# A change to a kernel

A Trainium2 kernel in Tile. Each change is traced through the code before it is run; then its result is given, and at the end why.

## The inputs

From the reference program:

~~~python
D_MODEL = 1024
BATCH = 1
SEQ = 256
DEPTH = 2
GRID_W = 64
CTX_LEN = 256
CHUNK = 64
GLA_HEADS = 4
GLA_DK = 64
GLA_DV = 128
GLA_GATE_RANK = 16
GLA_GATE_TAU = 16.0
ATT_Q_HEADS = 8
ATT_KV_HEADS = 2
ATT_HEAD_DIM = 64
ATT_GROUP = ATT_Q_HEADS // ATT_KV_HEADS
ROPE_AXIS_DIM = ATT_HEAD_DIM // 2
ROPE_THETA = 10000.0
Q_BLOCK = 128
HGRN_HEADS = 8
HGRN_DF = 128
HGRN_DV = D_MODEL // HGRN_HEADS
D_FF = ((8 * D_MODEL + 3 * 256 - 1) // (3 * 256)) * 256
EVEN_SIZES = (GLA_HEADS * GLA_DK, GLA_HEADS * GLA_DK, GLA_HEADS * GLA_DV, GLA_HEADS * GLA_DV, 2 * GLA_GATE_RANK,
              ATT_Q_HEADS * ATT_HEAD_DIM, ATT_KV_HEADS * ATT_HEAD_DIM, ATT_KV_HEADS * ATT_HEAD_DIM)
ODD_SIZES = (HGRN_HEADS * HGRN_DF,) * 3 + (HGRN_HEADS * HGRN_DV,) * 2
EVEN_MIX = GLA_HEADS * GLA_DV + ATT_Q_HEADS * ATT_HEAD_DIM
ODD_MIX = HGRN_HEADS * HGRN_DV
N_HEADS = 16
N_KV_HEADS = 4
HEAD_DIM = D_MODEL // N_HEADS
GROUP = N_HEADS // N_KV_HEADS
ROT_DIM = HEAD_DIM // 4
TOP_K = 2
def setup_inputs(seed=0):
    out = dict(first_inputs(seed))
    for name, value in second_inputs(seed + 1).items():
        if name != "x":
            out[name + "_2"] = value
    return out
def setup_inputs(seed=0):
    import zlib
    import numpy as np
    out = dict(_drawn_inputs(seed))
    spreads = {}
    factors = {'gla_b_gate': 4.051,
     'gla_out_norm': 10.73,
     'att_q_norm': 8.0,
     'att_k_norm': 8.0,
     'hgrn_lower_bounds': 7.287,
     'hgrn_out_norm': 14.629,
     'sinks_2': 8.0,
     'norm_post_mix': 3.277,
     'norm_pre_ffn': 2.768,
     'norm_post_ffn': 3.286}
    for name, (base, spread) in spreads.items():
        noise = np.random.default_rng([zlib.crc32(name.encode()), seed]).standard_normal(out[name].shape)
        drawn = base * np.exp(spread * noise) if base else spread * noise
        out[name] = jnp.asarray(drawn.astype(out[name].dtype))
    for name, factor in factors.items():
        out[name] = (out[name] * factor).astype(out[name].dtype)
    return out
~~~

## The kernel

This version passes the check below. Parts that the changes do not touch are left out, as marked.

~~~python
# ... lines 1 to 6 stand in the diff
from concourse import bass_utils, mybir
F32 = mybir.dt.float32
F32R = mybir.dt.float32r
BF16 = mybir.dt.bfloat16
I32 = mybir.dt.int32
AF = mybir.ActivationFunctionType
ALU = mybir.AluOpType
AX = mybir.AxisListType
PSUM = bass.MemoryType.PSUM
P = 128
D = 1024
KC = D // P
T = 256
FF = 2816
# ... lines 21 to 28 left out
MORE = 3
# ... lines 30 to 61 left out
def weave(*gens):
    live = list(gens)
    while live:
        for g in list(live):
            try:
                next(g)
            except StopIteration:
                live.remove(g)
class Weights:
# ... lines 71 to 78 left out
    def extend(self, pool, n):
        self.more, self.base = pool, self.ring
        self.ring += n
# ... lines 82 to 85 left out
    def add(self, key, src, pieces=None, raw=False, shape=None):
        _, kc, n = shape or src.shape
# ... lines 88 to 90 left out
        self.specs.append((key, src, kc, n))
# ... lines 92 to 94 left out
    def by_rows(self, key, src, shape=None):
        _, kc, n = shape or src.shape
        st = max(1, self.piece // n)
        if shape is None and kc * n > UNIT:
            m = UNIT // n
            for a in range(0, kc, m):
                self.by_rows(key, src[:, a:min(a + m, kc), :])
            return
        self.add(key, src, [(a, min(a + st, kc), 0, n) for a in range(0, kc, st)], shape=shape)
    def by_cols(self, key, src):
        _, kc, n = src.shape
        st = max(128, self.piece // kc // 128 * 128)
        m = UNIT // kc
        for c in range(0, n, m):
            w = min(m, n - c)
            self.add(key, src[:, :, c:c + w], [(0, kc, a, min(a + st, w)) for a in range(0, w, st)])
    def by_cols2(self, key, src, key2, src2):
        m = UNIT // src.shape[1]
        for c in range(0, src.shape[2], m):
            a = len(self.pieces)
            w = min(m, src.shape[2] - c)
            self.by_cols(key, src[:, :, c:c + w])
# ... lines 117 to 124 left out
    def _load(self, upto):
        nc = self.k.nc
        while self.loaded < len(self.specs) and self.loaded <= upto and self.loaded - self.done < self.ring:
            key, src, kc, n = self.specs[self.loaded]
# ... lines 129 to 168 left out
    def next(self, key, n=None):
        i = self.at
        while key[0] != "mod" and self.specs[self.pieces[i][0]][0][0] == "mod":
            self.k.mod_tile(*self.specs[self.pieces[i][0]][0][1:])
            i = self.at
        if i:
            s, _, raw = self.pieces[i - 1]
# ... lines 176 to 179 left out
        assert self.specs[s][0] == key, (self.specs[s][0], key)
# ... lines 181 to 183 left out
    def count(self, kn):
        i = self.at
        while kn > 0:
            k0, k1, _, _ = self.pieces[i][1]
# ... lines 188 to 190 left out
    def take(self, key, m):
        return [self.next(key, self.look + 1 - j) for j in range(m)]
class Kern:
    def __init__(self, tc, I, out, dbg=None):
        self.tc, self.nc, self.I, self.out, self.dbg = tc, tc.nc, I, out, dbg or {}
# ... lines 196 to 210 left out
    def rsqrt(self, x, n, scale, eps, pool):
# ... lines 212 to 222 left out
        for _ in range(3):
# ... lines 224 to 230 left out
    def lin_nat(self, *a, **k):
        for _ in self.g_nat(*a, **k):
            pass
    def g_nat(self, xs, tiles, key, nb, evac, tail=0):
# ... lines 235 to 243 left out
        for b in range(nb):
            ps = None
            k = 0
            while k < kn:
                if tail and b == nb - 1 and self.W.count(kn - k) <= tail:
                    break
                p = self.W.next(key)
                n = p[1][3] - p[1][2]
                ps = ps or [self.ps() for _ in tiles]
                for j, t in enumerate(tiles):
                    k2 = mms(j, t, p, k)
                k = k2
                yield
            if k < kn:
                held = self.W.take(key, self.W.count(kn - k))
                n = held[0][1][3] - held[0][1][2]
                ps = ps or [self.ps() for _ in tiles]
            for j, t in enumerate(tiles):
                if k < kn:
# ... lines 263 to 265 left out
                    if j == len(tiles) - 1:
                        self.W.prime()
                evac(b, j, ps[j][:, :n], n)
                yield
    def lin_T(self, *a, **k):
        for _ in self.g_T(*a, **k):
            pass
    def g_T(self, xs, t0, n, key, nb, evac, halves=False):
        hi, lo = xs
        cb = 0
        while cb < nb:
            (wh, wl), (k0, k1, n0, n1) = self.W.next(key)
            for c in range(0, n1 - n0, P):
# ... lines 279 to 282 left out
                    for kk in range(k1):
                        self.mm3(ps[:m, a:a + st], (wh[:, kk, c:c + m], wl[:, kk, c:c + m]),
                                 (hi[:, kk, t0 + a:t0 + a + st], lo[:, kk, t0 + a:t0 + a + st]), kk == 0, kk == k1 - 1)
                evac(cb, ps[:m, :n])
                cb += 1
                yield
    def rows3(self, ap, c0, n, r0=0, kc=KC):
        return ap[r0:r0 + kc * P, c0:c0 + n].rearrange("(k p) n -> p k n", p=P)
    def cut(self, n, st=512):
        return [(a, min(st, n - a)) for a in range(0, n, st)]
    def plan_mod(self, l, b0, b1):
        for b in range(b0, b1):
            for r in range(0, KC, 4):
                self.W.add(("mod", l, b), self.rows3(self.I["mod_w"][l], 512 * b, 512, r * P, 4), raw=True)
# ... lines 297 to 310 stand in the diff
                    for g in range(2)]
        return src
    def setup(self, const, tmp):
        nc, I = self.nc, self.I
        base = const.tile([P, NBASE], F32, name="base")
        nc.scalar.dma_start(base, I["k_base"])
        self.ident = base[:, IDENT:IDENT + P]
        self.lvl = [base[:, LVL + P * a:LVL + P * (a + 1)] for a in range(7)]
        self.sel = base[:, SEL:SEL + 2]
        va = tmp.tile([P, P], F32, name="va")
        vb = tmp.tile([P, P], F32, name="vb")
        vc = tmp.tile([P, P], F32, name="vc")
        nc.scalar.dma_start(vb[96:98, :], I["gla_b_gate"][0, 0].rearrange("(a b) -> a b", b=P))
        nc.scalar.dma_start(vb[98:100, :], I["gla_b_gate"][0, 1].rearrange("(a b) -> a b", b=P))
# ... lines 325 to 327 left out
        names = ("norm_pre_mix", "norm_pre_ffn", "norm_post_mix", "norm_post_ffn",
                 "ln_mix_g_2", "ln_mix_b_2", "ln_ffn_g_2", "ln_ffn_b_2")
        for a, n in enumerate(names):
            nc.gpsimd.dma_start(va[16 * a:16 * a + 16, :], I[n].rearrange("l (a b) -> (l a) b", b=P))
        nc.gpsimd.dma_start(vc[0:32, :], I["hgrn_lower_bounds"].rearrange("d l (a b) -> (d l a) b", b=P))
        cols = const.tile([P, 3, P], F32, name="cols")
        for a, (v, r) in enumerate(((vb, 116), (va, 128), (vc, 32))):
# ... lines 335 to 339 left out
        self.col = {n: cols[:, 1, 16 * a:16 * a + 16].rearrange("p (l a) -> p l a", l=2) for a, n in enumerate(names)}
        self.c_lb = cols[:, 2, 0:32].rearrange("p (d l a) -> p d l a", d=2, l=2)
        eps = const.tile([P, 2], F32, name="eps")
# ... lines 343 to 345 left out
        sT = const.tile([P, 8, 32], F32, name="sT")
# ... lines 347 to 349 left out
        self.mcol = [const.tile([P, 48, 2], F32, name=f"mcol{l}") for l in range(2)]
    def mod_tile(self, l, b):
        nc = self.nc
        ps = self.ps("t")
        for r in range(2):
            (w, _), _ = self.W.next(("mod", l, b))
            for q in range(4):
                nc.tensor.matmul(ps[32 * q:32 * q + 32, :], self.sT[:, 4 * r + q, :], w[:, q, :], start=r == 0, stop=r == 1)
        rt = self.rows.tile([P, 512], F32, tag="modrow", name="rt")
        nc.scalar.copy(rt, ps)
        p2 = self.ps("t")
        for c in range(4):
            nc.tensor.matmul(p2[:, 2 * c:2 * c + 2], rt[:, c * P:(c + 1) * P], self.sel, start=True, stop=True)
        nc.vector.tensor_tensor(self.mcol[l][:, 4 * b:4 * b + 4, :], p2[:, 0:8].rearrange("p (a r) -> p a r", r=2),
                                self.c_modb[:, l, 4 * b:4 * b + 4].unsqueeze(2).to_broadcast([P, 4, 2]), op=ALU.add)
    def scale_col(self, l, vec, gain, pool, name, one):
        t = pool.tile([P, 8, 2], F32, name=name)
        g = self.col[gain][:, l, :].unsqueeze(2).to_broadcast([P, 8, 2])
        m = self.mcol[l][:, vec * 8:vec * 8 + 8, :]
        self.nc.vector.scalar_tensor_tensor(t, m, 1.0 if one else 0.0, g, op0=ALU.add, op1=ALU.mult)
        return t
    def bcast_row(self, dst, cols):
        nc = self.nc
        for h in range(2):
            ps = self.ps("t")
            for c in range(4):
                nc.tensor.matmul(ps[:, c * P:(c + 1) * P], cols[:, 4 * h + c:4 * h + c + 1].to_broadcast([P, P]),
                                 self.ident, start=True, stop=True)
            nc.scalar.copy(dst[:, h * 512:(h + 1) * 512], ps)
    def to_hT(self, xn, hT, t0, nch):
        nc = self.nc
        for c2 in range(0, nch, 2):
            ps = self.ps("t")
            for c in range(2):
                for t in range(2):
                    nc.tensor.transpose(ps[:, (2 * c + t) * P:(2 * c + t + 1) * P],
                                        xn[:, t, (c2 + c) * P:(c2 + c + 1) * P], self.ident)
# ... lines 387 to 393 left out
    def rsqrt1(self, x, scale, e, tag):
# ... lines 395 to 402 left out
        for _ in range(3):
# ... lines 404 to 406 left out
    def rms_T(self, x, xn, hT, t0, A, B):
        nc, w = self.nc, self.work
        ss = w.tile([P, 1], F32, tag="ss", name="ss", bufs=4)
        nc.scalar.activation(xn, x, AF.Square, accum_out=ss)
        y = self.rsqrt1(ss, 1.0 / D, 1e-6, "n")
        nc.vector.tensor_scalar(xn[:, :512], x[:, :512], y, None, op0=ALU.mult)
        nc.scalar.activation(xn[:, 512:], x[:, 512:], AF.Copy, scale=y)
        self.tile_T(xn, hT, t0, A, B)
    def tile_T(self, xn, hT, t0, A, B):
        nc = self.nc
        for g in range(2):
            ps = self.ps("t")
            for c in range(4):
                nc.tensor.transpose(ps[:, c * P:(c + 1) * P], xn[:, (4 * g + c) * P:(4 * g + c + 1) * P], self.ident)
# ... lines 421 to 427 left out
    def post_half(self, pool, o, src, g, h, early):
# ... lines 429 to 435 left out
        if h == 0:
            e = w.tile([P, 1], F32, tag="phe", name="phe", bufs=4)
            nc.vector.tensor_scalar(e, ss, 1.0 / D, 1e-6, op0=ALU.mult, op1=ALU.add)
            early.append(e)
    def post_end(self, x, o, early):
        y = self.rsqrt1(early[2], 1.0 / D, early[1], "p")
# ... lines 442 to 444 left out
    def ffn(self, key, hT, ntok, parts, pool, ev, tail=0, halves=0):
        nc = self.nc
        nt = ntok // P
        mx = max(nf for _, nf in parts)
        for pi, (f0, nf) in enumerate(parts):
            hi = pool.tile([P, mx, ntok], F32R, tag="ffhi", name="ffhi")
            lo = pool.tile([P, mx, ntok], F32R, tag="fflo", name="fflo")
            for f in range(nf):
# ... lines 453 to 460 left out
                self.lin_T(hT, 0, ntok, key + "g", 1, ev_g, hv)
                self.lin_T(hT, 0, ntok, key + "u", 1, ev_u, hv)
            self.lin_nat((hi[:, :nf, :], lo[:, :nf, :]), list(range(nt)), key + "d", 2,
                         lambda b, j, ps, n: ev(pi, b, j, ps), tail if pi == len(parts) - 1 else 0)
# ... lines 465 to 490 left out
    def recur(self, pool, G, hpp, K, Q, f, q0, Sd, So):
# ... lines 492 to 497 left out
        while h <= P:
# ... lines 499 to 501 left out
            ps = [self.ps(self.rtag) for _ in range(hpp)]
# ... lines 503 to 533 left out
            yield
# ... lines 535 to 538 left out
    def diag_scores(self, G, hpp, NB, Sd, terms, scale):
        nc = self.nc
        ps = [self.ps(self.rtag) for _ in range(hpp)]
        for g in range(G):
            for b in range(NB):
                for e in range(hpp):
                    tt = terms(e, g, b)
                    for i, (a, r) in enumerate(tt):
# ... lines 547 to 571 left out
    def readout(self, G, hpp, s, Sd, So, Q, q0, st, v, h0, gsil, gt0):
# ... lines 573 to 575 left out
        ps = [self.ps(self.rtag) for _ in range(hpp)]
        b0 = (s * T - q0) // P
        for g in range(G):
            for it in range(2):
                for e in range(hpp):
# ... lines 581 to 583 left out
                    qi = (b0 + it) * P
# ... lines 585 to 588 left out
                    for jt in range(2):
                        nc.tensor.matmul(out, (Sd if jt == it else So)[:, e, g, b0 + jt, :], v[:, 2 * s + jt, c:c + P],
                                         start=jt == 0 and st is None, stop=jt == 1)
        ss = self.work.tile([P, 2 * NH], F32, tag="ssh", name="ssh")
        junk = self.work.tile([P, D], BF16, tag="junk", name="junk", bufs=1)
# ... lines 594 to 618 left out
        nc.scalar.activation(p[:, :n], ps, AF.Exp, bias=nb, scale=scale, accum_out=sm)
        if sink is not None:
            se = w.tile([P, 1], F32, tag="se", name="se", bufs=4)
            nc.scalar.activation(se, sink, AF.Exp, bias=nb)
            nc.vector.tensor_tensor(sm, sm, se, op=ALU.add)
        ri = w.tile([P, 1], F32, tag="ri", name="ri", bufs=4)
        nc.vector.reciprocal(ri, sm)
        nc.vector.tensor_scalar(p[:, :n], p[:, :n], ri, None, op0=ALU.mult)
        pt = self.ps("t")
        for c in range(n // P):
            nc.tensor.transpose(pt[:, c * P:(c + 1) * P], p[:, c * P:(c + 1) * P], self.ident)
        nc.scalar.copy(PT[:, :n // P, slot, :], pt[:, :n].rearrange("p (c t) -> p c t", t=P))
    def plan_even(self):
# ... lines 632 to 640 stand in the diff
            self.W.by_rows("eo", self.rows3(w, c0, 512, 0, 4))
            self.W.by_rows("eo", self.pair_rows(w, c0, 512, 512), shape=(P, 4, 512))
    def bload(self, pool, ap, n, name, eng=None):
        t = pool.tile([P, n], F32, name=name)
        (eng or self.nc.gpsimd).dma_start(t, bass.AP(tensor=ap.tensor, offset=ap.offset, ap=[[0, P], [1, n]]))
        return t
    def even_mixer(self, hT, mixT_of, xp, B2, B3):
        nc, I, tc = self.nc, self.I, self.tc
        v = nc.vector
        with ExitStack() as st:
            keep = st.enter_context(tc.tile_pool(name="ekeep", bufs=1))
            gon = self.bload(keep, I["gla_out_norm"], P, "gon")
            gqk = keep.tile([P, 640], F32, name="gqk")
# ... lines 654 to 657 left out
            rope = keep.tile([P, 2, 64], F32, name="rope")
            nc.gpsimd.dma_start(rope, I["k_rope"].rearrange("(t p) n -> p t n", p=P))
            vv = B2[:, :2048].rearrange("p (a b) -> p a b", a=4)
            gs = B2[:, 2048:].rearrange("p (a b) -> p a b", a=4)
            fg = B3[:, :2048].rearrange("p (a d b) -> p a d b", a=2, d=2)
            qr = B3[:, 2048:3072].rearrange("p (a b) -> p a b", a=2)
            kr = B3[:, 3072:].rearrange("p (a b) -> p a b", a=2)
            with tc.tile_pool(name="gtmp", bufs=2) as gt:
# ... lines 666 to 671 left out
                def ev_qk(c, ps):
                    if c < 2:
                        nc.scalar.activation(qr[:, c, :], ps, AF.Copy, scale=0.125)
                    else:
                        nc.scalar.copy(kr[:, c - 2, :], ps)
                self.lin_T(hT, 0, 512, "eqk", 4, ev_qk)
                for c in range(4):
# ... lines 679 to 689 left out
                    nc.scalar.activation(fg[:, pr, 1 - d, :], m, AF.Exp, scale=1.0 / 16.0)
            att = st.enter_context(tc.tile_pool(name="att", bufs=1))
            gp = st.enter_context(tc.tile_pool(name="gla", bufs=1))
            qk = att.tile([P, 4, 640], F32, tag="qk", name="qk")
            av = att.tile([P, 4, P], F32, name="av")
            self.lin_nat(hT, range(4), "eaq", 1, lambda b, j, ps, n: self.pair_copy(qk[:, j, :512], ps))
            def ev_kv(b, j, ps, n):
                nc.scalar.copy(qk[:, j, 512:640], ps[:, :P])
                nc.scalar.copy(av[:, j, :], ps[:, P:])
            self.lin_nat(hT, range(4), "ekv", 1, ev_kv)
            g_att = self.even_att(att, qk, av, gqk, rope, mixT_of)
            next(g_att)
            self.lin_nat(hT, range(4), "ev", 1, lambda b, j, ps, n: nc.scalar.copy(vv[:, j, :], ps))
            def ev_og(b, j, ps, n):
                nc.scalar.activation(gs[:, j, :], ps, AF.Silu)
                g = gs[:, j, :].rearrange("p (a b) -> p a b", b=P)
# ... lines 706 to 712 stand in the diff
        for pr in range(2):
            qk = xp.tile([P, 2, 1, 2, 512], F32, tag="xl", name="glaQK")
            Q, K = qk[:, 0], qk[:, 1]
            f = fg[:, pr:pr + 1]
            q1, k1 = qr[:, pr, :], kr[:, pr, :]
            v.tensor_tensor(Q[:, 0], f[:, 0], q1.unsqueeze(1).to_broadcast([P, 2, 512]), op=ALU.mult)
            nc.scalar.copy(K[:, 0], k1.unsqueeze(1).to_broadcast([P, 2, 512]))
            S = xp.tile([P, 2, 2, 1, 4, P], F32, tag="xc", name="glaS")
            Sd, So = S[:, 0], S[:, 1]
            self.diag_scores(1, 2, 4, Sd, lambda e, g, b: [(k1[e * 64:e * 64 + 64, b * P:(b + 1) * P],
                                                            q1[e * 64:e * 64 + 64, b * P:(b + 1) * P])], 2.0)
            yield
            yield from self.recur(gp, 1, 2, K, Q, f, 0, Sd, So)
            sta = self.ctx_state(gp, 1, 2, K, vv, 2 * pr)
            yield
            for s in range(2):
                self.readout(1, 2, s, Sd, So, Q, 0, sta if s else None, vv, 2 * pr, gs, 2 * s)
                c = 2 * pr
                self.to_hT(gs[:, 2 * s:2 * s + 2, c * P:(c + 2) * P], (mixT[0][:, c:c + 2], mixT[1][:, c:c + 2]), s * T, 2)
                yield
    def pair_copy(self, dst, ps):
        self.nc.scalar.copy(dst.rearrange("p (j g d) -> p g j d", g=2, d=64), ps.rearrange("p (g j d) -> p g j d", g=2, d=64))
    def even_att(self, att, qk, av, gqk, rope, mixT_of):
# ... lines 736 to 738 left out
        for t in range(4):
# ... lines 740 to 747 left out
            xp = qk[:, t, :]
            if t >= 2:
                xx = xp.rearrange("p (h i r) -> p h i r", r=2, i=32)
# ... lines 751 to 761 left out
            for j in range(4):
                nc.tensor.transpose(ps[:, j * P:(j + 1) * P], xp[:, j * P:(j + 1) * P], self.ident)
            nc.scalar.copy(qT[:, :, t * P:(t + 1) * P], ps.rearrange("p (j t) -> p j t", t=P))
            ps = self.ps("t")
            nc.tensor.transpose(ps[:, :P], xp[:, 512:640], self.ident)
            v.tensor_copy(kT[:, t * P:(t + 1) * P], ps[:, :P])
        yield
        mixT = mixT_of()
        yield mixT
        for t in range(4):
# ... lines 772 to 774 left out
            for j in range(4):
# ... lines 776 to 780 left out
                yield
# ... lines 782 to 786 left out
            hi = mixT[0][:, 4:8, t * P:(t + 1) * P]
            nc.scalar.copy(hi, pv)
            v.tensor_tensor(mixT[1][:, 4:8, t * P:(t + 1) * P], pv, hi, op=ALU.subtract)
            yield
    def plan_odd(self):
        w = self.I["odd_w_in"][0]
        for b in range(2):
            self.W.by_rows("oi", self.rows3(w, 3072 + 512 * b, 512))
        for b in range(2):
            self.W.by_rows("og", self.rows3(w, 4096 + 512 * b, 512))
        for b in range(4):
            for k, a in (("oq", 0), ("of", 1024), ("ob", 2048)):
                self.W.by_cols(k, self.rows3(w, a + 256 * b, 256))
    def odd_mixer(self, hT, mixT_of, B0, B1, out):
        nc, I, tc = self.nc, self.I, self.tc
        v = nc.vector
        with ExitStack() as st:
            keep = st.enter_context(tc.tile_pool(name="okeep", bufs=1))
            hon = self.bload(keep, I["hgrn_out_norm"], P, "hon")
            lb = keep.tile([P, 2, 2, 8], F32, name="lb")
# ... lines 807 to 810 left out
            vv = B0.rearrange("p (a b) -> p a b", a=4)
            gs = B1[:, :2048].rearrange("p (a b) -> p a b", a=2)
            K = B1[:, 2048:].rearrange("p (g d t) -> p g d t", g=2, d=2)
            self.lin_nat(hT, range(4), "oi", 2, lambda b, j, ps, n: nc.scalar.copy(vv[:, j, b * 512:(b + 1) * 512], ps))
            def ev_og(b, j, ps, n):
                g = gs[:, j, b * 512:(b + 1) * 512]
# ... lines 817 to 820 left out
            def project(r):
                q = keep.tile([P, 2, T], F32, tag="fq", name="fq", bufs=2)
                f = keep.tile([P, 2, 2, 512], F32, tag="ff", name="ff", bufs=2)
                r += [q, f]
                yield from self.g_T(hT, T, T, "oq", 2, lambda c, ps: nc.scalar.activation(q[:, c, :], ps, AF.Silu))
                for d, k in ((0, "of"), (1, "ob")):
                    yield from self.g_T(hT, 0, 512, k, 2, lambda c, ps: nc.scalar.activation(f[:, c, 1 - d, :], ps, AF.Tanh, scale=0.5))
            def recurrence(h0, q, f):
                Q = keep.tile([P, 2, 2, T], F32, tag="oQ", name="oQ")
                for g in range(2):
                    for d in range(2):
                        v.tensor_scalar(f[:, g, 1 - d, :], f[:, g, 1 - d, :], lb[:, 1, d, h0 + g:h0 + g + 1],
                                        lb[:, 0, d, h0 + g:h0 + g + 1], op0=ALU.mult, op1=ALU.add)
                        v.tensor_scalar(K[:, g, d, :], f[:, g, 1 - d, :], -1.0, 1.0, op0=ALU.mult, op1=ALU.add)
                    v.tensor_tensor(Q[:, g], f[:, g, :, T:], q[:, g, :].unsqueeze(1).to_broadcast([P, 2, T]), op=ALU.mult)
                Sd = keep.tile([P, 1, 2, 2, P], F32, tag="oSd", name="oSd")
                So = keep.tile([P, 1, 2, 2, P], F32, tag="oSo", name="oSo")
                self.diag_scores(2, 1, 2, Sd, lambda e, g, b: [(K[:, g, d, T + b * P:T + (b + 1) * P],
                                                                q[:, g, b * P:(b + 1) * P]) for d in range(2)], 1.0)
                yield
                yield from self.recur(keep, 2, 1, K, Q, f, T, Sd, So)
                sta = self.ctx_state(keep, 2, 1, K, vv, h0)
                yield
                self.readout(2, 1, 1, Sd, So, Q, T, sta, vv, h0, gs, 0)
            self.rtag = "sc"
# ... lines 846 to 859 stand in the diff
    def run(self, start="", stop=""):
        nc, tc, I = self.nc, self.tc, self.I
        with ExitStack() as es:
            const = es.enter_context(tc.tile_pool(name="const", bufs=1))
            self.work = es.enter_context(tc.tile_pool(name="work", bufs=2))
            wp = es.enter_context(tc.tile_pool(name="wring", bufs=RING, side="right"))
            sp = es.enter_context(tc.tile_pool(name="wsplit", bufs=SPLIT, side="right"))
            xp = es.enter_context(tc.tile_pool(name="xres", bufs=1))
            self.pp = {t: es.enter_context(tc.tile_pool(name="ps" + t, bufs=b, space=PSUM))
                       for t, b in (("mm", 4), ("t", 2), ("sc", 2))}
            self.W = W = Weights(self, RING, SPLIT - 1, wp, sp)
            f0 = [(0, 8), (8, 7), (15, 7)]
            f1 = [(0, 22)]
# ... lines 873 to 880 stand in the diff
            self.plan_second(0)
            self.plan_second(1)
            self.plan_moe()
            self.plan_ple(1)
            W.prefetch()
            with tc.tile_pool(name="stmp", bufs=1) as tmp:
                self.setup(const, tmp)
            def load_x():
                xc, xl = (xp.tile([P, 2, D], F32, tag=n, name=n) for n in ("xc", "xl"))
                nc.scalar.dma_start(xc, I["ctx"][0].rearrange("(t p) d -> p t d", p=P))
                nc.scalar.dma_start(xl, I["x"][0].rearrange("(t p) d -> p t d", p=P))
                return [xc[:, 0], xc[:, 1], xl[:, 0], xl[:, 1]]
            first = es.enter_context(ExitStack())
            hp = first.enter_context(tc.tile_pool(name="hp", bufs=1))
# ... lines 895 to 899 left out
            def rms4(j, x, xn, hT, A, l, vec):
                self.rms_T(x[j], xn[:, j, :], hT, j * P, A[:, :, seg[j]], self.mcol[l][:, 8 * vec:8 * vec + 8, seg[j]])
            x = load_x()
            with tc.tile_pool(name="rows", bufs=1) as self.rows:
                for b in range(4):
                    self.mod_tile(0, b)
                A1 = self.scale_col(0, 1, "norm_pre_mix", const, "A1_0", True)
                hT = new_hT(0)
                xn = big(2).rearrange("p (a b) -> p a b", a=4)
                for j in range(4):
                    rms4(j, x, xn, hT, A1, 0, 0)
                mixT = self.even_mixer(hT, lambda: new_hT(0), xp, big(2), big(3))
            if "mixT" in self.dbg:
                self.dump("mixT", mixT[0].bitcast(F32)); self.dump("mixTl", mixT[1].bitcast(F32))
# ... lines 914 to 916 left out
            g2 = self.scale_col(0, 2, "norm_post_mix", const, "g2_0", False)
            g5 = self.scale_col(0, 5, "norm_post_ffn", const, "g5_0", False)
            A2 = self.scale_col(0, 4, "norm_pre_ffn", const, "A2_0", True)
            with tc.tile_pool(name="l0g", bufs=1) as gp:
                with tc.tile_pool(name="l0o", bufs=1) as op:
                    og = op.tile([P, 4, D], F32, name="og")
                    xn = og
                    G = [op.tile([P, D], F32, name=f"G{r}") for r in range(2)]
                    for r in range(2):
                        self.bcast_row(G[r], g2[:, :, r])
                    hT = new_hT(2)
                    early = [[] for _ in range(4)]
                    def ev_o(b, j, ps, n):
                        self.post_half(op, og[:, j, :], ps, G[seg[j]], b, early[j])
                        if b == 1:
                            self.post_end(x[j], og[:, j, :], early[j])
                            rms4(j, x, xn, hT, A2, 0, 3)
                    self.lin_nat(mixT, range(4), "eo", 2, ev_o, SPLIT)
# ... lines 935 to 937 left out
                G5 = [gp.tile([P, D], F32, name=f"G5{r}") for r in range(2)]
                for r in range(2):
                    self.bcast_row(G5[r], g5[:, :, r])
                with tc.tile_pool(name="ffn0", bufs=1) as fp, tc.tile_pool(name="rows", bufs=1) as self.rows:
                    o4 = big(0).rearrange("p (a b) -> p a b", a=4)
                    early = [[] for _ in range(4)]
                    nxt = []
                    def ev0(pi, b, j, ps):
# ... lines 946 to 952 left out
                        if not nxt:
                            nxt.append(self.scale_col(1, 1, "norm_pre_mix", const, "A1_1", True))
                            nxt.append(big(1).rearrange("p (a b) -> p a b", a=4))
                            nxt.append(new_hT(2))
                        self.post_half(fp, o4[:, j, :], o, G5[seg[j]], b, early[j])
                        if b == 1:
                            self.post_end(x[j], o4[:, j, :], early[j])
                            rms4(j, x, nxt[1], nxt[2], nxt[0], 1, 0)
                    self.ffn("f0", hT, 512, f0, fp, ev0, SPLIT, 2)
                    hT = nxt[2]
            for j, n in ((0, "x_ctx0"), (2, "x_lat0")):
                for t in range(2):
                    self.dump(n, x[j + t], lambda d: d[:, t, :])
            if stop == "l0":
                return
            x = x[2:]
            g2 = self.scale_col(1, 2, "norm_post_mix", const, "g2_1", False)
            g5 = self.scale_col(1, 5, "norm_post_ffn", const, "g5_1", False)
            A2 = self.scale_col(1, 4, "norm_pre_ffn", const, "A2_1", True)
            o2 = xp.tile([P, 2, D], F32, tag="xc", name="o2")
            post = []
            def out1(mixT):
                early = [[] for _ in range(2)]
                def ev_o(b, j, ps, n):
                    if not post:
                        post.append(es.enter_context(tc.tile_pool(name="hq", bufs=1, side="right")))
                        post.append(first.enter_context(tc.tile_pool(name="l1", bufs=1)))
                        G = post[1].tile([P, D], F32, name="G")
                        self.bcast_row(G, g2[:, :, 0])
                        hq = post[0]
                        post.extend((G, self.pair_q(hq, 0), post[1].tile([P, 2, D], F32, name="xn")))
                    _, l1, G, hT, xn = post
                    self.post_half(l1, o2[:, j, :], ps, G, b, early[j])
                    if b == 1:
                        self.post_end(x[j], o2[:, j, :], early[j])
                        self.rms_T(x[j], xn[:, j, :], hT, j * P, A2[:, :, 0], self.mcol[1][:, 24:32, 0])
                return self.g_nat(mixT, range(2), "oo", 2, ev_o, SPLIT)
            g_out = self.odd_mixer(hT, lambda: new_hT(2, T), big(0), big(1), out1)
            for _ in g_out:
                pass
            hq, hT = post[0], post[3]
            for t in range(2):
                self.dump("xmix_lat1", x[t], lambda d: d[:, t, :])
            first.close()
            with tc.tile_pool(name="ffn1", bufs=1) as fp:
                G = fp.tile([P, D], F32, name="G")
                self.bcast_row(G, g5[:, :, 0])
                early = [[] for _ in range(2)]
                nxt = []
                def ev1(pi, b, j, ps):
                    if not nxt:
                        nxt.append(self.pair_q(hq, 2))
                    self.post_half(fp, o2[:, j, :], ps, G, b, early[j])
                    if b == 1:
                        self.post_end(x[j], o2[:, j, :], early[j])
                        for g in range(2):
                            self.half_T(x[j], g, nxt[0], j * P)
                self.ffn("f1", hT, T, f1, fp, ev1, SPLIT)
            for t in range(2):
                self.dump("x_lat1", x[t], lambda d: d[:, t, :])
            if stop == "l1":
                return
            self.second(es, x, nxt[0], hq, xp, stop)
    @staticmethod
    def pair_q(hq, i):
        return tuple(hq.tile([P, 8, T], F32R, tag=f"q{i + j}", name=f"q{j}") for j in range(2))
    def plan_second(self, i):
        I, W = self.I, self.W
        for b in range(3):
            W.by_rows(f"qkv{i}", self.rows3(I["w_qkv_2"][i], 512 * b, 512))
        for c0 in (0, 512):
            for r0 in (0, 512):
                W.by_rows(f"wo{i}", self.pair_rows(I["w_o_2"][i], c0, 512, r0), shape=(P, 4, 512))
        if i == 0:
            self.plan_ffn("f2", I["w_ffn_gate_2"][0], I["w_ffn_up_2"][0], I["w_ffn_down_2"][0], [(0, 14), (14, 14)])
            self.plan_ple(i)
    def plan_ple(self, i):
        I, W = self.I, self.W
        for h in range(2):
            W.by_rows(f"pp{i}", self.rows3(I["w_ple_proj_2"][i], 512 * h, 512, kc=2))
        for h in range(2):
            W.by_rows(f"pg{i}", self.rows3(I["w_ple_gate_2"][i], 512 * h, 512))
    def rope2_tables(self, pool):
        nc, v = self.nc, self.nc.vector
        I = self.I
# ... lines 1038 to 1053 left out
        for j, (turn, add) in enumerate(((0.25, np.pi / 2), (0.0, 0.0))):
# ... lines 1055 to 1064 left out
    def attn2(self, i, hT, cs, mixT, neg, sinks):
        nc, v, tc = self.nc, self.nc.vector, self.tc
        with tc.tile_pool(name=f"att2{i}", bufs=1) as ap:
            qkv = ap.tile([P, 2, 1536], F32, name="qkv")
            def ev(b, j, ps, n):
# ... lines 1070 to 1073 left out
            self.lin_nat(hT, range(2), f"qkv{i}", 3, ev)
# ... lines 1075 to 1096 left out
            for t in range(2):
                n = P * (t + 1)
                for G in range(2):
                    po = self.ps("mm")
                    PT = [ap.tile([P, 2, 4, P], F32, tag="PT2", name="PT2", bufs=4) for _ in range(2)]
# ... lines 1102 to 1117 left out
                    hi = mixT[0][:, 4 * G:4 * G + 4, t * P:(t + 1) * P]
                    nc.scalar.copy(hi, pv)
                    v.tensor_tensor(mixT[1][:, 4 * G:4 * G + 4, t * P:(t + 1) * P], pv, hi, op=ALU.subtract)
# ... lines 1121 to 1124 left out
    def ln_end(self, x, xn, acc, hT, t0, rows, cols):
# ... lines 1126 to 1131 left out
        v.tensor_scalar(xn[:, :512], x[:, :512], mv[:, 0:1], y, op0=ALU.subtract, op1=ALU.mult)
        nc.scalar.activation(xn[:, 512:], x[:, 512:], AF.Identity, scale=y, bias=nm)
        self.tile_T(xn, hT, t0, *cols)
        for h in range(2):
            sl = slice(h * 512, (h + 1) * 512)
            nc.gpsimd.tensor_tensor(x[:, sl], xn[:, sl], rows[0][:, sl], op=ALU.mult)
            nc.gpsimd.tensor_tensor(x[:, sl], x[:, sl], rows[1][:, sl], op=ALU.add)
    def ln_params(self, pool, what, i):
        I = self.I
        gn, bn = f"ln_{what}_g_2", f"ln_{what}_b_2"
        return ((self.bload(pool, I[gn][i], D, "lng", self.nc.scalar), self.bload(pool, I[bn][i], D, "lnb", self.nc.scalar)),
                (self.col[gn][:, i, :], self.col[bn][:, i, :]))
    def ple_proj(self, i, pool, xp):
# ... lines 1145 to 1149 left out
        pl = xp.tile([P, 2, D], F32, tag="xc", name="pl")
# ... lines 1151 to 1153 left out
    def ple(self, i, x, pl, hT, pool, done):
        nc, v = self.nc, self.nc.vector
        def ev(b, j, ps, n):
# ... lines 1157 to 1162 left out
        self.lin_nat(hT, range(2), f"pg{i}", 2, ev, SPLIT)
    def second(self, es, x, hT, hq, xp, stop):
        nc, v, tc, I = self.nc, self.nc.vector, self.tc, self.I
        c2 = es.enter_context(tc.tile_pool(name="c2", bufs=1))
        neg = c2.tile([P, 2 * P], BF16, name="neg")
        with tc.tile_pool(name="neg32", bufs=1) as tmp:
# ... lines 1169 to 1182 left out
        for i in range(2):
            a = 2 if i == 0 else 0
            mixT = self.pair_q(hq, 2 - a)
            self.attn2(i, hT, cs, mixT, neg, sinks if i else None)
            with tc.tile_pool(name=f"s2{i}", bufs=1) as sp:
                rows, cols = self.ln_params(sp, "mix", i)
                xn = sp.tile([P, 2, D], F32, name="xn")
                hT = self.pair_q(hq, a)
                acc = [[], []]
                def ev_o(b, j, ps, n):
                    resid(True, b, j, ps)
                    self.ln_half(x[j], b, acc[j])
                    if b:
                        self.ln_end(x[j], xn[:, j, :], acc[j], hT, j * P, rows, cols)
                self.lin_nat(mixT, range(2), f"wo{i}", 2, ev_o, SPLIT)
# ... lines 1198 to 1200 left out
            with ExitStack() as st:
                sp = st.enter_context(tc.tile_pool(name=f"s3{i}", bufs=1))
                rows, cols = self.ln_params(sp, "ffn", i)
                acc2 = [[], []]
                if i == 0:
                    h2 = []
                    xn = sp.tile([P, 2, D], F32, name="xn")
                    def ev_f(pi, b, j, ps):
                        if not h2:
                            h2.append(self.pair_q(hq, 2 - a))
                        resid(pi == 0, b, j, ps)
                        if pi == 1:
                            self.ln_half(x[j], b, acc2[j])
                            if b:
                                self.ln_end(x[j], xn[:, j, :], acc2[j], h2[0], j * P, rows, cols)
                    with tc.tile_pool(name="ffn2", bufs=1) as fp:
                        self.ffn("f2", hT, T, [(0, 14), (14, 14)], fp, ev_f, SPLIT)
                    pl = self.ple_proj(i, sp, xp)
                    h2 = h2[0]
                else:
                    self.moe(x, hT, self.pair_q(hq, 2 - a))
# ... lines 1222 to 1224 left out
                    sp = st.enter_context(tc.tile_pool(name="tail", bufs=1))
                    xn = sp.tile([P, 2, D], F32, name="xn")
                    h2 = self.pair_q(hq, 2 - a)
                    pl = self.ple_proj(i, sp, xp)
                    for j in range(2):
                        for h in range(2):
                            self.ln_half(x[j], h, acc2[j])
                        self.ln_end(x[j], xn[:, j, :], acc2[j], h2, j * P, rows, cols)
                dumps(f"z{i}")
                hT = self.pair_q(hq, a)
# ... lines 1235 to 1244 left out
            if i == 0:
                self.W.extend(es.enter_context(tc.tile_pool(name="wmore", bufs=MORE)), MORE)
    def plan_moe(self):
        I, W = self.I, self.W
        g, u, d = I["w_exp_gate_2"][0], I["w_exp_up_2"][0], I["w_exp_down_2"][0]
        for e in range(NEXP):
            for b in range(8):
                if b < 7:
                    W.by_rows("xg", self.rows3(g[e], 512 * b, 512))
                    W.by_rows("xu", self.rows3(u[e], 512 * b, 512))
                if b:
                    W.by_rows("xd", self.rows3(d[e], 0, D, 512 * (b - 1), 4))
    def route(self, x, hT, pool):
        nc, v, I = self.nc, self.nc.vector, self.I
# ... lines 1259 to 1309 left out
    def moe(self, x, hT, xs):
        tc = self.tc
        with ExitStack() as es:
# ... lines 1313 to 1319 left out
            with tc.tile_pool(name="moe", bufs=1) as mp:
# ... lines 1321 to 1362 left out
    def expert(self, mp, e, xe, gate, OT, x):
        nc, v = self.nc, self.nc.vector
        W = self.W
        y = [self.ps("sc") for _ in range(2)]
        def down(b, hT):
            k = 0
            while k < 4:
                (wh, wl), (k0, k1, _, _) = W.next("xd")
# ... lines 1371 to 1377 left out
        for b in range(7):
            gu = []
            for key in ("xg", "xu"):
                ps = self.ps("mm")
                k = 0
                while k < KC:
                    (wh, wl), (k0, k1, _, _) = W.next(key)
# ... lines 1385 to 1409 left out
    def overflow(self, x, hT, late, mi):
        nc, v, tc, I = self.nc, self.nc.vector, self.tc, self.I
        wg, wu, wd = (I[n][0] for n in ("w_exp_gate_2", "w_exp_up_2", "w_exp_down_2"))
        most = nc.values_load(mi[0:1, 0:1], min_val=0, max_val=2 * P)
        with tc.If(most > P):
            with tc.tile_pool(name="ovf", bufs=1) as op:
                xT = op.tile([P, KC, T], F32, name="oxT")
                v.tensor_tensor(xT, hT[0].bitcast(F32), hT[1].bitcast(F32), op=ALU.add)
                cur = op.tile([P, 1], F32, name="cur")
                v.memset(cur, 0.0)
                with tc.For_i(0, NEXP) as e:
                    mk = op.tile([P, NEXP], F32, name="mk")
                    v.tensor_scalar(mk, self.iota8, cur, None, op0=ALU.is_equal)
# ... lines 1423 to 1426 left out
                    for b in range(7):
                        gu = []
                        for w in (wg, wu):
                            wt = op.tile([P, KC, 512], F32, tag="owt", name="owt", bufs=2)
                            nc.sync.dma_start(wt, w[bass.ds(e, 1)].rearrange("o (k p) n -> p (o k) n", p=P)[:, :, b * 512:(b + 1) * 512])
                            pp = [self.ps("mm") for _ in range(2)]
# ... lines 1433 to 1436 left out
                        wt = op.tile([P, 4, D], F32, tag="owt", name="owt", bufs=2)
                        nc.sync.dma_start(wt, wd[bass.ds(e, 1)].rearrange("o (k p) n -> p (o k) n", p=P)[:, 4 * b:4 * b + 4, :])
# ... lines 1439 to 1453 left out
                    v.tensor_scalar(cur, cur, 1.0, None, op0=ALU.add)
_INS = ["x", "c", "ctx", "c_ctx", "mod_w", "mod_b", "norm_pre_mix", "norm_post_mix", "norm_pre_ffn", "norm_post_ffn",
        "even_w_in", "gla_w_gate", "gla_b_gate", "gla_out_norm", "att_q_norm", "att_k_norm", "even_w_out",
        "odd_w_in", "hgrn_lower_bounds", "hgrn_out_norm", "odd_w_out", "ffn_w_gate", "ffn_w_up", "ffn_w_down",
# ... lines 1458 to 1460 left out
def kernel(**inputs):
# ... lines 1462 to 1466 left out
    out = nc.dram_tensor("out_0_dram", (1, T, D), F32, kind="ExternalOutput").ap()
# ... lines 1468 to 1471 left out
~~~

## The check

Each version is built for the chip and then run in the instruction-level simulator with its race detector on. The run must end, and the outputs must be finite and agree with the reference within bounds. A version can fail by a data race, a semaphore race, a deadlock, NaN or inf, wrong values, a read of memory that it has not written, or a refusal by the build. The simulator fills memory that was never written with NaN and refuses most reads of bytes that still belong to an earlier tile. Tile gives a tile its slot at its first write; tiles of one tag take their slots in the order in which the code first writes them, while other ready work may be reordered; a deadlock over slots is found when the kernel is built.

## Change 1, to the kernel above

~~~diff
--- before.py
+++ after.py
@@ -1,6 +1,6 @@
 import numpy as np
 from contextlib import ExitStack
-from itertools import islice
+from itertools import chain, islice
 import concourse.bass as bass
 import concourse.bacc as bacc
 import concourse.tile as tile
@@ -297,14 +297,13 @@
     def plan_ffn(self, key, wg, wu, wd, parts, mods=0):
         m = 0
         for f0, nf in parts:
-            for a, n in self.cut(nf * P):
+            for a, n in self.cut(nf * P, 256):
                 self.W.by_cols2(key + "g", self.rows3(wg, f0 * P + a, n), key + "u", self.rows3(wu, f0 * P + a, n))
                 if m < mods:
-                    self.plan_mod(1, m, m + 2)
-                    m += 2
+                    self.plan_mod(1, m, m + 1)
+                    m += 1
             for c0 in (0, 512):
-                for a, n in self.cut(nf, 8):
-                    self.W.by_rows(key + "d", self.rows3(wd, c0, 512, (f0 + a) * P, n))
+                self.W.by_rows(key + "d", self.rows3(wd, c0, 512, f0 * P, nf))
     def pair_rows(self, w, c0, n, r0):
         def src(v):
             return [(v[g * 64:(g + 1) * 64], w[r0 + 256 * g:r0 + 256 * g + 256, c0:c0 + n].rearrange("(k p) n -> p k n", p=64))
@@ -632,9 +631,13 @@
         w = self.I["even_w_in"][0]
         self.W.by_cols("ez", self.rows3(w, 1536, 32))
         self.W.by_cols("eqk", self.rows3(w, 0, 512))
-        for i, (k, a, n) in enumerate((("eaq", 1568, 512), ("ekv", 2080, 256), ("ev", 512, 512), ("eog", 1024, 512))):
-            self.plan_mod(0, 4 + 2 * i, 6 + 2 * i)
+        for k, a, n in (("eaq", 1568, 512), ("ekv", 2080, 256), ("ev", 512, 512), ("eog", 1024, 512)):
             self.W.by_rows(k, self.rows3(w, a, n))
+        self.plan_mod(0, 4, 12)
+    def mods(self, l, b0, b1):
+        for b in range(b0, b1):
+            self.mod_tile(l, b)
+            yield
     def plan_even_out(self):
         w = self.I["even_w_out"][0]
         for c0 in (0, 512):
@@ -706,7 +709,7 @@
                 v.tensor_tensor(g, g, gon.unsqueeze(1).to_broadcast([P, 4, P]), op=ALU.mult)
             self.lin_nat(hT, range(4), "eog", 1, ev_og)
             mixT = next(g_att)
-            weave(g_att, self.even_gla(gp, xp, qr, kr, fg, vv, gs, mixT))
+            weave(g_att, self.even_gla(gp, xp, qr, kr, fg, vv, gs, mixT), self.mods(0, 4, 12))
         return mixT
     def even_gla(self, gp, xp, qr, kr, fg, vv, gs, mixT):
         nc, v = self.nc, self.nc.vector
@@ -846,14 +849,15 @@
             nxt = []
             for _ in project(nxt):
                 pass
+            self.rows = keep
             for i in range(3):
                 cur, nxt = nxt, []
-                weave(recurrence(2 * i, *cur), project(nxt))
+                weave(recurrence(2 * i, *cur), chain(project(nxt), self.mods(1, 4, 8 if i == 2 else 4)))
             mixT = mixT_of()
             for i in range(3):
                 self.to_hT(gs[:, :, i * 256:(i + 1) * 256], [m[:, 2 * i:2 * i + 2] for m in mixT], 0, 2)
             g_out = out(mixT)
-            weave(recurrence(6, *nxt), islice(g_out, 3))
+            weave(recurrence(6, *nxt), chain(self.mods(1, 8, 12), islice(g_out, 3)))
             self.to_hT(gs[:, :, 768:1024], [m[:, 6:8] for m in mixT], 0, 2)
             self.rtag = "mm"
         return g_out
@@ -873,8 +877,9 @@
             self.plan_mod(0, 0, 4)
             self.plan_even()
             self.plan_even_out()
-            self.plan_ffn("f0", I["ffn_w_gate"][0], I["ffn_w_up"][0], I["ffn_w_down"][0], f0, 12)
+            self.plan_ffn("f0", I["ffn_w_gate"][0], I["ffn_w_up"][0], I["ffn_w_down"][0], f0, 4)
             self.plan_odd()
+            self.plan_mod(1, 4, 12)
             for c0 in (0, 512):
                 W.by_rows("oo", self.rows3(I["odd_w_out"][0], c0, 512))
             self.plan_ffn("f1", I["ffn_w_gate"][1], I["ffn_w_up"][1], I["ffn_w_down"][1], f1)
~~~

### Trace

1. The hunks in order.
 - Import of `chain`.
 - `plan_ffn`: column cuts of 256 instead of 512, one modulation block per cut instead of two, and one `by_rows` call per down half.
 - `plan_even`: layer-0 blocks 4 to 11 now stand after "eog" in the weight order. A new generator `mods` calls `mod_tile`, which uses PSUM tag "t" twice, tag "modrow", and `self.mcol[l]`.
 - `even_mixer`: the weave gains `self.mods(0, 4, 12)`.
 - `odd_mixer`: `self.rows = keep`, `mods(1, 4, 8)` after the last `project`, and `mods(1, 8, 12)` before three steps of `g_out`.
 - `run`: `plan_ffn` for f0 gets `mods` 4 instead of 12, and `plan_mod(1, 4, 12)` comes after `plan_odd`.

2. `plan_ffn` counts. f0 is [(0, 8), (8, 7), (15, 7)]. Part 0 has 1024 columns, so four cuts of 256; m runs 0, 1, 2, 3 and stops at 4. Blocks 0 to 3 of layer 1 therefore all enter during part 0. Parts 1 and 2 have 896 columns: 256, 256, 256, 128, with no block added. In the old code the cuts number 2 + 2 + 2, two blocks each, giving the 12 blocks that covered `mods=12`.

3. Does the finer cut break the consumption of "f0g" and "f0u"? `ffn` calls `lin_T(..., key + "g", 1, ...)`, then the same for "u", one 128-column block at a time. All cuts are multiples of 128. The interleaving inside `by_cols2` and the value of UNIT are left out, so its exact piece order cannot be recomputed. For the down half, `by_rows` with nf 8 or 7 covers the same rows as the old `cut(nf, 8)` did. For f1, nf is 22; `if shape is None and kc * n > UNIT` splits it again, and `g_nat` counts k pieces rather than specs. The printed lines show no mismatch.

4. Weight order in the even layer. The plan is blocks (0, 0..3), ez, eqk, eaq, ekv, ev, eog, then (0, 4..11), then eo. The four `mod_tile(0, b)` in `run` take the first. `even_gla` and `even_att` show no `W.next` in their printed lines, so inside the weave only `mods(0, 4, 12)` draws weights. First trip: b = 4 asks for ("mod", 0, 4), the next piece. Last trip: b = 11. The assertion `self.specs[s][0] == key` holds for each on this order.

5. Who reads `mcol[0]` blocks 4 to 11? `scale_col(0, 2, ...)`, `(0, 5, ...)` and `(0, 4, ...)`, and `rms4(j, x, xn, hT, A2, 0, 3)` in `ev_o`, stand after `self.even_mixer(...)` returns, and `weave` loops `while live`, so all eight blocks have been issued by then. Layer 0 reads only written columns: vec 5 reads 40:48, which are blocks 10 and 11.

6. Do PSUM "t" slots jam in that weave? The pool has two bufs. `mod_tile` takes `ps`, copies it to `rt`, then takes `p2` and reads it by the vector add, all in one generator step. The visible users of "t" (`to_hT`, the softmax's `pt`) also finish within one step. The tag of the accumulator in `even_att` (lines 772 to 786) is left out. Nothing printed holds a "t" tile across a yield, and no cycle can be shown.

7. Engines and memories of `mod_tile`: matmuls into PSUM, a scalar copy PSUM to SBUF, and a vector add with one PSUM input and one SBUF input. The Trainium skill's PSUM page allows a VectorE instruction one tensor input from PSUM. `self.rows` in the even layer is the open pool "rows". In the odd layer that pool has closed, and `self.rows = keep` names the open "okeep" before the first `mods`.

8. Weight order in the odd layer: oi, og, four groups of oq, of, ob, then (1, 4..11), then oo. `project` runs once alone and once in each of i = 0, 1, 2, so four groups are spent at the end of the last `project`. For i = 0 and 1, `mods(1, 4, 4)` is empty. For i = 2, `chain` runs `mods(1, 4, 8)` only after `project` ends. The next weave runs `mods(1, 8, 12)` and then `islice(g_out, 3)`, whose first `next("oo")` finds "oo". The order agrees here too.

9. When are blocks 4 to 11 of layer 1 read? `mod_tile(1, b)` writes `self.mcol[l][:, 4 * b:4 * b + 4, :]`, so after f0 only columns 0:16 of `mcol[1]` are written. Within f0, `scale_col(1, 1, ...)` reads 8:16 and `rms4(..., 1, 0)` reads 0:8: both covered by blocks 0 to 3, whose pieces precede the down weights of part 0, so `next` draws them in time.

10. After layer 0, `run` executes, before `odd_mixer` is called:
 `g2 = self.scale_col(1, 2, "norm_post_mix", const, "g2_1", False)`
 `g5 = self.scale_col(1, 5, "norm_post_ffn", const, "g5_1", False)`
 `A2 = self.scale_col(1, 4, "norm_pre_ffn", const, "A2_1", True)`
 These read `mcol[1]` columns 16:24, 40:48 and 32:40, that is blocks 4-5, 10-11 and 8-9. The diff does not touch these lines.

11. Could something else have written those columns? `self.mcol` is made as the last act of `setup` with `const.tile`, and no memset follows it in the printed `setup`. The printed writer is the vector add of `mod_tile`. Could an automatic call in `W.next` bring the blocks earlier? It draws only the piece at `self.at`, and in the plan (1, 4) follows every "ob"; the last "ob" is taken inside `odd_mixer`. So no.

12. Could the scheduler delay the `scale_col` reads past the later writes? Tile records dependencies in traced order: the read comes first, so the later `mod_tile` write is a write after a read and must wait for it. No order gives g2 the right values.

13. Effect: `scalar_tensor_tensor` takes in bytes of `mcol[1]` that were never written. `const` is the first pool, opened for the whole run, so the tile holds the NaN fill. g2 would then go by `bcast_row(G, g2[:, :, 0])` into the residual, and A2 into `rms_T`.

14. Ranking. The read in step 10 is certain on every schedule. The left-out `by_cols2` and `even_att` lines leave only unproved doubts. NaN downstream is the consequence of the unwritten read, which is met first. The forecast is a read of never-written memory at `scale_col(1, 2, ...)`, with NaN in the output as the nearest alternative.

Verdict before the run: it reads memory that it has not written, or goes out of bounds (chance of passing: 3 in 100).

### Result

The version read memory that it had not written, or went out of bounds.

~~~text
RuntimeError: Attempt to read data for sbuf tensor mcol1_126 (id: 18) accessed memory that's uninitialized
~~~

## Trying a fix

Step 10 found it: the message's mcol1_126 is the layer-1 `mcol` tile, still unwritten in columns 16:24, 32:40 and 40:48. The three `scale_col` calls must follow `mods(1, 8, 12)`; the first `ev_o` call does, because `chain` starts `g_out` only afterwards.

~~~diff
--- before.py
+++ after.py
@@ -972,7 +972,4 @@
                 return
             x = x[2:]
-            g2 = self.scale_col(1, 2, "norm_post_mix", const, "g2_1", False)
-            g5 = self.scale_col(1, 5, "norm_post_ffn", const, "g5_1", False)
-            A2 = self.scale_col(1, 4, "norm_pre_ffn", const, "A2_1", True)
             o2 = xp.tile([P, 2, D], F32, tag="xc", name="o2")
             post = []
@@ -981,4 +978,6 @@
                 def ev_o(b, j, ps, n):
                     if not post:
+                        g2 = self.scale_col(1, 2, "norm_post_mix", const, "g2_1", False)
+                        A2 = self.scale_col(1, 4, "norm_pre_ffn", const, "A2_1", True)
                         post.append(es.enter_context(tc.tile_pool(name="hq", bufs=1, side="right")))
                         post.append(first.enter_context(tc.tile_pool(name="l1", bufs=1)))
@@ -986,6 +985,6 @@
                         self.bcast_row(G, g2[:, :, 0])
                         hq = post[0]
-                        post.extend((G, self.pair_q(hq, 0), post[1].tile([P, 2, D], F32, name="xn")))
-                    _, l1, G, hT, xn = post
+                        post.extend((G, self.pair_q(hq, 0), post[1].tile([P, 2, D], F32, name="xn"), A2))
+                    _, l1, G, hT, xn, A2 = post
                     self.post_half(l1, o2[:, j, :], ps, G, b, early[j])
                     if b == 1:
@@ -997,4 +996,5 @@
                 pass
             hq, hT = post[0], post[3]
+            g5 = self.scale_col(1, 5, "norm_post_ffn", const, "g5_1", False)
             for t in range(2):
                 self.dump("xmix_lat1", x[t], lambda d: d[:, t, :])
~~~

All eight late blocks are traced before `g_out` takes its first step, so g2 and A2 read written columns at the first `ev_o`, and g5 reads after `odd_mixer`. The mixer's shift in columns 24:32 is covered too. Tile count and sizes stay equal, and `const` already receives A1_1 inside `ev0`. The remaining risk is a hidden fault in the layer-1 part that the stopped run never reached, or a changed slot order; neither looks likely. Chance of passing: 86 in 100.

The patched version passed the check.

The pass confirms that later reads remove the unwritten read; the hunks were not tested singly, nor was the patched version run on a chip. It cures the fault, giving up only the early placement of the three calls. "The three `scale_col` calls must follow `mods(1, 8, 12)`" is too wide: vector 2 needs blocks 4-5, so it could stand at the start of `out1`. "The mixer's shift in columns 24:32" is the shift passed with A2, before the FFN.

## Why change 1 failed

The deciding rule, every column written before it is read, comes from the code and the message. In the kernel before the change, f0 had six cuts with two blocks each, so all twelve blocks of layer 1 were drawn by the end of f0, ahead of the three calls. A chip would be harmed: by the code the gains come from whatever SBUF held, not from the modulation (not run).

The trace in hindsight. Steps 9 to 11 decided it: columns written against columns read, then the search for another writer. The result confirms the unwritten read. Steps 3 and 6 rested partly on left-out lines (`by_cols2`, `even_att`); they were left open. The patched version keeps the finer cuts and the even weave, so its pass shows that neither trips this check. No second fault showed.

To carry over. When a change moves the production of parts of a shared table later in the program, list each reader's column range and check that its writers are still issued before it, including readers in lines that the diff leaves alone.
